# A change to a kernel

A Trainium2 kernel in raw Bass. Each change is traced through the code before it is run; then its result is given, and at the end why.

## The inputs

From the reference program:

~~~python
D_MODEL = 1024
BATCH = 1
SEQ = 2048
DEPTH = 1
PLE_DIM = 256
RWKV_HEADS = 8
RWKV_HEAD_DIM = 64
RWKV_WIDTH = RWKV_HEADS * RWKV_HEAD_DIM
DECAY_LORA = 64
AAA_LORA = 64
MV_LORA = 32
GATE_LORA = 128
LNX_EPS = 64e-5
SWA_Q_HEADS = 8
SWA_KV_HEADS = 2
SWA_HEAD_DIM = 64
SWA_GROUP = SWA_Q_HEADS // SWA_KV_HEADS
SWA_WIDTH = SWA_Q_HEADS * SWA_HEAD_DIM
SWA_KV_WIDTH = SWA_KV_HEADS * SWA_HEAD_DIM
WINDOW = 128
BLOCK = 128
ATTN_SCALE = 1.0 / math.sqrt(SWA_HEAD_DIM)
REL_BUCKETS = 32
REL_MAX_DIST = 128
MIX_WIDTH = RWKV_WIDTH + SWA_WIDTH
D_FF = 4 * D_MODEL
NORM_EPS = 1e-6
RWKV_COLS = 3 * RWKV_WIDTH + DECAY_LORA + AAA_LORA + GATE_LORA
SWA_COLS = SWA_WIDTH + 2 * SWA_KV_WIDTH
IN_COLS = RWKV_COLS + SWA_COLS
kernel_name = "hymba_rwkv7_swa_sink_hybrid"
_drawn_inputs = setup_inputs
def setup_inputs(seed: int = 0) -> dict:
    key = jax.random.key(seed)
    ks = iter(jax.random.split(key, 40))
    f32 = jnp.float32
    def nrm(shape, scale):
        return jax.random.normal(next(ks), shape, f32) * scale
    def gain(shape):
        return 1.0 + nrm(shape, 0.05)
    L, Lm1 = DEPTH, DEPTH - 1
    return {
        "x": nrm((BATCH, SEQ, D_MODEL), 1.0),
        "p": nrm((DEPTH, BATCH, SEQ, PLE_DIM), 1.0),
        "norm_mix_g": gain((L, D_MODEL)),
        "w_in": nrm((L, D_MODEL, IN_COLS), D_MODEL ** -0.5),
        "mu_shift": jax.random.uniform(next(ks), (L, RWKV_COLS), f32),
        "w0": jax.random.uniform(next(ks), (L, RWKV_WIDTH), f32, -5.0, 0.0),
        "w_up": nrm((L, DECAY_LORA, RWKV_WIDTH), 0.1),
        "a0": nrm((L, RWKV_WIDTH), 0.1),
        "a_up": nrm((L, AAA_LORA, RWKV_WIDTH), 0.5 * AAA_LORA ** -0.5),
        "g_up": nrm((L, GATE_LORA, RWKV_WIDTH), GATE_LORA ** -0.5),
        "vres_down": nrm((Lm1, D_MODEL, MV_LORA), D_MODEL ** -0.5),
        "mu_vres": jax.random.uniform(next(ks), (Lm1, MV_LORA), f32),
        "v0": 1.0 + nrm((Lm1, RWKV_WIDTH), 0.1),
        "vres_up": nrm((Lm1, MV_LORA, RWKV_WIDTH), 0.5 * MV_LORA ** -0.5),
        "k_k": 0.85 + nrm((L, RWKV_WIDTH), 0.05),
        "k_a": 1.0 + nrm((L, RWKV_WIDTH), 0.05),
        "r_k": nrm((L, RWKV_HEADS, RWKV_HEAD_DIM), 0.1),
        "lnx_g": gain((L, RWKV_WIDTH)),
        "lnx_b": nrm((L, RWKV_WIDTH), 0.01),
        "sinks": nrm((L, SWA_Q_HEADS), 1.0),
        "rel_bias": nrm((REL_BUCKETS, SWA_Q_HEADS), 0.5),
        "w_out": nrm((L, MIX_WIDTH, D_MODEL), MIX_WIDTH ** -0.5),
        "norm_mlp_g": gain((L, D_MODEL)),
        "w_ff_up": nrm((L, D_MODEL, D_FF), D_MODEL ** -0.5),
        "w_ff_down": nrm((L, D_FF, D_MODEL), D_FF ** -0.5),
        "ple_proj": nrm((L, PLE_DIM, D_MODEL), PLE_DIM ** -0.5),
        "ple_norm_g": gain((L, D_MODEL)),
        "ple_gate": nrm((L, D_MODEL, D_MODEL), D_MODEL ** -0.5),
        "final_norm_g": gain((D_MODEL,)),
    }
def setup_inputs(seed=0):
    import zlib
    import numpy as np
    out = dict(_drawn_inputs(seed))
    spreads = {}
    factors = {'w_up': 3.183,
     'a0': 3.799,
     'k_k': 14.715,
     'k_a': 2.73,
     'lnx_g': 3.455,
     'lnx_b': 30.276,
     'sinks': 8.0,
     'ple_norm_g': 3.36,
     'rel_bias': 3.228}
    for name, (base, spread) in spreads.items():
        noise = np.random.default_rng([zlib.crc32(name.encode()), seed]).standard_normal(out[name].shape)
        drawn = base * np.exp(spread * noise) if base else spread * noise
        out[name] = __import__('jax').numpy.asarray(drawn.astype(out[name].dtype))
    for name, factor in factors.items():
        out[name] = (out[name] * factor).astype(out[name].dtype)
    return out
~~~

## The kernel

This version passes the check below. Parts that the changes do not touch are left out, as marked.

~~~python
from contextlib import ExitStack
import numpy as np
import concourse.bass as bass
from concourse import mybir
F32 = mybir.dt.float32
F32R = mybir.dt.float32r
ALU = mybir.AluOpType
ACT = mybir.ActivationFunctionType
AX = mybir.AxisListType
P = 128
SEQ, D, PLE, FF = 2048, 1024, 256, 4096
DK = D // P
TILES = SEQ // P
HEADS, HD = 8, 64
RW = HEADS * HD
PAIRS = RW // P
# ... lines 17 to 29 left out
SUB = 32
# ... lines 31 to 64 left out
def head_rows():
    f = np.arange(P) // HD
# ... lines 67 to 86 left out
        assert len(self.place) == len(steps)
    def mark(self, step):
        assert self.steps[self.seen % len(self.steps)] == step, (self.steps[self.seen % len(self.steps)], step)
        self.seen += 1
        return self.sem
    def done(self, n, step):
        return self.sem, n * len(self.steps) + self.place[step] + 1
each = lambda s, a, b: [f"{s}{i}_{j}" for i in range(a) for j in range(b)]
upto = lambda s, n: [f"{s}{i}" for i in range(n)]
NORM_PE = upto("turn", 4)
NORM_DVE = [f"{s}{j}" for j in range(TPB) for s in ("inv", "xn")] + upto("lo", DK)
NORM_ACT = [f"{s}{j}" for j in range(TPB) for s in ("ss", "rms")] + upto("hi", DK)
# ... lines 99 to 105 stand in the diff
           "exp0", "esink0", "exp1", "esink1", "att", "y_rms"]
# ... lines 107 to 114 stand in the diff
def per_group(step, tail):
    out = []
    for g in range(HG):
        out += step(g, "up") + (tail if g == HG - 1 else []) + step(g, "down")
    return out
FIN_PE = (each("out", 2, 4) + upto("turn", DK)
          + per_group(lambda g, s: [f"up{g}_{i}" for i in range(8)] if s == "up" else [f"down{g}_{n}_{j}" for n in range(2) for j in range(4)],
                      ["pt"])
          + each("ple", 2, 4) + upto("xt", DK) + each("gate", 2, 4))
FIN_PE.insert(FIN_PE.index("up0_0") + 1, "inv_row")
for _turned, _last in (("turn0", "out1_3"), ("xt0", "ple1_3")):
    FIN_PE.remove(_turned)
    FIN_PE.insert(FIN_PE.index(_last), _turned)
FIN_ACT = (upto("ss0_", 4) + upto("ss1_", 3) + upto("hi", 4) + ["ss1_3"] + [f"hi{k}" for k in range(4, DK)] + ["rms", "inv_row"]
           + per_group(lambda g, s: [f"{s}{g}_{i}" for i in range(8) for s in ("square", "exact")] if s == "up" else [], upto("p_hi", 2))
           + each("e_copy", 2, 4)[:-1] + ["x2_hi0", "e_copy1_3"] + [f"x2_hi{k}" for k in range(1, DK)] + [f"{s}{j}" for s in ("ess", "erms") for j in range(4)]
           + each("sig", 2, 4))
FIN_DVE = (each("out_add", 2, 4) + upto("lo", 4) + ["ss"] + [f"lo{k}" for k in range(4, DK)] + ["inv"]
           + per_group(lambda g, s: [f"{s}{g}_{i}" for i in range(8) for s in ("relu", "h_lo")] if s == "up"
                       else [f"down_add{g}_{n}_{j}" for n in range(2) for j in range(4)], upto("p_lo", 2))
           + upto("x2_lo", DK) + [f"{s}{j}" for j in range(4) for s in ("einv", "e_norm")]
           + [f"{s}{n}_{j}" for n in range(2) for j in range(4) for s in ("gmul", "x_add")])
END_ACT = upto("sum0_", 4) + ["sum1_0", "rms0"] + [f"{s}{j - (s == 'left')}" for j in range(1, 4) for s in ("sum1_", "rms", "left")] + ["left3"]
END_DVE = upto("gained", 4) + ["rest"] + [f"{s}{j}" for j in range(4) for s in ("inv", "right")]
LAST_ACT = upto("fss", 4) + upto("frms", 4)
# ... lines 140 to 164 left out
def whole_program(norm, proj, mix, fin):
    for part in (norm(0), proj(0)):
# ... lines 167 to 178 left out
def finish_layer(nc, x, p, mixT, out, params, consts, ple_g, final_g, w_out, w_up, w_down, w_ple, w_gate, first_block):
# ... lines 180 to 182 left out
    with ExitStack() as ctx:
        sb = lambda n, s, d=F32: ctx.enter_context(nc.sbuf_tensor(n, s, d))
        sem = lambda n: ctx.enter_context(nc.semaphore(n))
        ps = ctx.enter_context(nc.psum_tensor("ps", [P, 8, 512], F32))
# ... lines 187 to 200 left out
        ones = sb("ones", [P, P])
        bias, sink = sb("bias", [P, HEADS, KEYS]), sb("sink", [P, HEADS])
        lora, gup = sb("lora", [P, RW]), sb("gup", [P, RW])
# ... lines 204 to 208 left out
        work = sb("work", [P, 7, RW])
        four = lambda i: work[:, i, :].rearrange("p (f t) -> p f t", f=PAIRS)
        SW, CUM, PINV, KK, AV, KM, T1 = range(7)
# ... lines 212 to 214 left out
        logit = work[:, KK:KM, :].rearrange("p w t -> p (w t)")[:, 0:4 * KEYS].rearrange("p (h t) -> p h t", h=4)
        pt = work[:, KK:T1 + 1, :].rearrange("p w t -> p (w t)")[:, 4 * KEYS:12 * KEYS].rearrange("p (kv j t) -> p kv j t", kv=2, j=PAIRS)
# ... lines 217 to 219 left out
        beta_t, alpha_t, kappa_t, v_t = sb("beta_t", [P, RW]), sb("alpha_t", [P, RW]), sb("kappa_t", [P, RW]), sb("v_t", [P, RW])
        gate, yb, rw = sb("gate", [P, PAIRS, P]), sb("yb", [P, PAIRS, P]), sb("rw", [P, PAIRS, P])
        ends = sb("ends", [P, PAIRS, 2])
        state = sb("state", [P, 2, PAIRS, HD])
# ... lines 224 to 226 left out
        xx = work[:, SW, :].rearrange("p (o q t) -> p o q t", o=2, q=HEADS)
        avt, xt64 = work[:, CUM, :], work[:, PINV, :].rearrange("p (q t) -> p q t", q=HEADS)
        wT = four(KK)
        sa, y, ysq = work[:, AV, :], work[:, KM, :], work[:, T1, :]
# ... lines 231 to 236 left out
        tok64 = lambda c: slice(c * CH, (c + 1) * CH)
        held64 = lambda c, a: tok64(c ^ a)
        four_tiles = [(f, a, c) for f in range(PAIRS) for a, c in ((0, 0), (1, 1), (1, 0), (0, 1))]
        half64 = lambda a: slice(a * HD, (a + 1) * HD)
        sub32 = lambda i: slice(i * SUB, (i + 1) * SUB)
        M0, M1, M2, M3 = 4, 5, 6, 7
# ... lines 243 to 261 left out
        mix_pe, mix_act, mix_dve = (Marks(sem("mix_pe"), MIX_PE), Marks(sem("mix_act"), MIX_ACT),
                                              Marks(sem("mix_dve"), MIX_DVE))
# ... lines 264 to 266 left out
        h_act, h_dve = Marks(sem("h_act"), upto("hi", 4)), Marks(sem("h_dve"), upto("lo", 4))
# ... lines 268 to 291 left out
        with nc.Block() as block:
            @block.sync
            def _(sp):
# ... lines 295 to 312 left out
                def load_qkv(t):
# ... lines 314 to 318 left out
                    if t:
                        sp.wait_ge(*mix_dve.done(t - 1, "v_turn"))
                    for i in range(P // SUB):
                        m0 = 0 if t else P // SUB - i
                        cols = slice(t * P + (i + m0) * SUB, t * P + (i + SEEN) * SUB)
                        sp.dma_start(v_raw[sub32(i), :, m0 * SUB:], zT[ZT - 1, :, cols].rearrange("(b d) t -> d b t", d=SUB)).then_inc(qkv_in, 16)
# ... lines 325 to 328 left out
                def load_v(t):
                    stored_z(t)
                    for i in range(P // SUB):
                        cols = slice(PADC + t * P + i * SUB, PADC + t * P + (i + 1) * SUB)
                        sp.dma_start(kappa_t[sub32(i), :].rearrange("d (b t) -> d b t", t=SUB),
# ... lines 334 to 339 left out
                def norm(b):
# ... lines 341 to 354 left out
                        if b == BLOCKS - 1 and f == 15:
                            load_h(0)
                        yield
                        if b < BLOCKS - 1 and f in (10, 12, 14, 16):
                            yield
                    if b == 0:
                        sp.wait_ge(set_up, 7)
                        load_qkv(0)
                        load_rw(0)
                        load_v(0)
                def mix(t):
                    for step in range(MIX_STEPS):
# ... lines 367 to 373 stand in the diff
                        if step == 18:
                            sp.wait_ge(*mix_act.done(t, "att"))
                            sp.dma_start(mixT[PAIRS:, :, t * P:(t + 1) * P].rearrange("f p t -> p f t"), attT).then_inc(att_stored, 16)
                        if step == 22 and t < TILES - 1:
                            sp.wait_ge(*mix_pe.done(t, "grow1"))
                            load_v(t + 1)
                        if step == 25:
                            sp.wait_ge(*mix_dve.done(t, "rw_gate"))
                            sp.dma_start(mixT[0:PAIRS, :, t * P:(t + 1) * P].rearrange("f p t -> p f t"), rw[:, :, :]).then_inc(rw_stored, 16)
                        yield
                def fin(b):
                    at = 0
# ... lines 386 to 446 left out
                whole_program(norm, proj, mix, fin)
# ... lines 448 to 450 left out
            def _(pe):
                T = nc.tensor
# ... lines 453 to 459 left out
                def norm_round(b, r):
# ... lines 461 to 465 left out
                    for k in (2 * r, 2 * r + 1):
                        for j in range(TPB):
                            mm = T.transpose(ps[:, norm_bank(b, k), j * P:(j + 1) * P], e[:, j, k * P:(k + 1) * P], ident)
                    mm.then_inc(norm_pe.mark(f"turn{r}"), 1)
                def norm(b):
                    pe.wait_ge(ident_in, 16)
                    for j in range(TPB):
                        pe.wait_ge(*norm_dve.done(b, f"xn{j}"))
                        for k in range(DK):
                            mm = T.transpose(ps[:, norm_bank(b, k), j * P:(j + 1) * P], e[:, j, k * P:(k + 1) * P], ident)
# ... lines 476 to 478 left out
                def proj(b):
                    hi, lo = hT[b % 2]
                    for f in range(ZT):
# ... lines 482 to 486 left out
                        if b == 0 and f == 1:
                            pe.wait_ge(ext_in, 32)
                            pe.wait_ge(relb_one, 1)
                            T.matmul(ps[0:HEADS, M0, 0:EXT], relb, oneh, start=True, stop=True).then_inc(ext_ps, 1)
                        dst = ps[:, f % 2, :]
                        for k in range(DK):
# ... lines 493 to 495 left out
                            mm = T.matmul(dst, wh, hi[:, k, :], start=(k == 0), stop=False)
                            if k == 0:
                                mm.then_inc(w_used, 1)
                            T.matmul(dst, wh, lo[:, k, :], start=False, stop=False)
                            mm = T.matmul(dst, wl, hi[:, k, :], start=False, stop=(k == DK - 1))
# ... lines 501 to 507 left out
                def mix(t):
# ... lines 509 to 511 left out
                    def scores(r):
                        for j in (2 * r, 2 * r + 1):
                            for i in range(P // SUB):
                                for kv in range(2):
                                    rows = half64(kv)
                                    mm = T.matmul(ps[sub32(i), M1 + kv, (j % 2) * KEYS:(j % 2 + 1) * KEYS], qT[rows, j, sub32(i)],
                                                  kT[rows, i * SUB:i * SUB + KEYS], start=True, stop=True)
                        mm.then_inc(mix_pe.mark(f"att{r}"), 1)
                    def probs_by_values():
                        for m in range(SEEN):
                            for i in range(P // SUB):
                                for kv in range(2):
                                    mm = T.matmul(ps[half64(kv), M0 + i, 0:P], v_win[sub32(i), m, half64(kv)],
                                                  pt[sub32(i), kv, :, m * SUB:(m + 1) * SUB], start=(m == 0), stop=(m == SEEN - 1))
                        mm.then_inc(mix_pe.mark("pv"), 1)
                    def tokens_major(name, bank, src):
                        for f in range(PAIRS):
                            mm = T.transpose(ps[:, bank, f * P:(f + 1) * P], src[:, f, :], ident)
# ... lines 530 to 535 left out
                    after(mix_act, "sig_g")
                    for f in range(PAIRS):
                        T.matmul(ps[:, M3, f * P:(f + 1) * P], lora[0:HD, f * P:(f + 1) * P], zs[0:HD, 12, :], start=True, stop=True)
                        mm = T.matmul(ps[:, M0, f * P:(f + 1) * P], lora[HD:P, f * P:(f + 1) * P], zs[HD:P, 12, :], start=True, stop=True)
                    mm.then_inc(mix_pe.mark("lora"), 1)
                    for f in range(PAIRS):
                        mm = T.matmul(ps[:, M1, f * P:(f + 1) * P], gup[:, f * P:(f + 1) * P], zs[:, 13, :], start=True, stop=True)
                    mm.then_inc(mix_pe.mark("gate"), 1)
                    after(mix_act, "kk_sq")
                    for f in range(PAIRS):
                        mm = T.matmul(ps[:, M2, 2 * f:2 * f + 2], four(T1)[:, f, :], ones[:, 0:P:HD], start=True, stop=True)
                    mm.then_inc(mix_pe.mark("norm"), 1)
                    yield
                    yield
# ... lines 550 to 564 stand in the diff
                    after(mix_dve, "alpha_t")
                    after(mix_dve, "kappa_t")
                    for g in range(2):
                        for f in (2 * g, 2 * g + 1):
                            for src, at in ((four(AV), 0), (four(KM), 2 * CH)):
                                for a in range(2):
                                    for c in range(2):
                                        at_f = (f % 2) * 4 * CH + at
                                        mm = T.matmul(ps[tok64(c), M0 + 2 * g + a, at_f:at_f + 2 * CH], src[half64(a), f, tok64(c)],
                                                      pp[half64(a), :, f, tok64(c)], start=True, stop=True)
                                    if f % 2 and at:
                                        mm.then_inc(mix_pe.mark(f"score{2 * g + a}"), 1)
                    yield
                    after(mix_dve, "mask0")
# ... lines 579 to 584 stand in the diff
                                      v_t[tok64(c), h * HD:(h + 1) * HD], start=True, stop=True)
                    mm.then_inc(mix_pe.mark("av"), 1)
                    pe.wait_ge(qkv_in, 16 * (2 + P // SUB) * (t + 1))
# ... lines 588 to 596 stand in the diff
                                              xx[sub32(i), 1, q, :], start=True, stop=True)
                        mm.then_inc(mix_pe.mark(f"mz{l}"), 1)
                        if l == 1:
                            after(mix_dve, "logit0")
                            scores(1)
                        yield
                    after(mix_dve, "inv")
                    for h in range(HEADS):
                        a, f = pair(h)
                        q = quad(f, a)
                        for c in range(2):
                            mm = T.matmul(ps[sub32(2 * c + 1), M0, q * SUB:(q + 1) * SUB], bm[sub32(2 * c), h, 0, SUB:], xx[sub32(2 * c), 0, q, :],
# ... lines 609 to 612 left out
                    for q in range(HEADS):
                        for c in range(2):
                            mm = T.matmul(ps[sub32(2 * c), M0, 256 + q * SUB:256 + (q + 1) * SUB], ax[sub32(2 * c + 1), q, :], xx[sub32(2 * c + 1), 1, q, :],
# ... lines 616 to 623 left out
                    after(mix_act, "att")
                    for h in range(HEADS):
                        a, f = pair(h)
                        for c in range(2):
                            T.matmul(ps[half64(a), M0 + c, f * CH:(f + 1) * CH], alpha_t[tok64(c), h * HD:(h + 1) * HD],
                                     xt64[tok64(c), quad(f, a), :], start=True, stop=True)
                    for h in range(HEADS):
                        a, f = pair(h)
                        for c in range(2):
                            mm = T.matmul(ps[tok64(c), M2 + a, f * HD:(f + 1) * HD], xt64[tok64(c), quad(f, a), :], avt[tok64(c), h * HD:(h + 1) * HD],
# ... lines 634 to 636 left out
                    def state_grow(c):
                        for h in range(HEADS):
                            a, f = pair(h)
                            dst = ps[half64(a), M0 + c, f * HD:(f + 1) * HD]
                            mm = T.matmul(dst, beta_t[tok64(c), h * HD:(h + 1) * HD], sa[tok64(c), h * HD:(h + 1) * HD],
# ... lines 642 to 647 left out
                    for h in range(HEADS):
                        a, f = pair(h)
                        mm = T.matmul(ps[tok64(0), M2 + a, f * HD:(f + 1) * HD], wT[half64(a), f, tok64(0)], state[half64(a), 0, f, :],
                                      start=False, stop=(f == PAIRS - 1))
                    mm.then_inc(mix_pe.mark("sa0"), 1)
                    for h in range(HEADS):
                        a, f = pair(h)
                        for c in range(2):
                            T.matmul(ps[half64(a), M0 + c, f * HD:(f + 1) * HD], kappa_t[tok64(c), h * HD:(h + 1) * HD],
                                     v_t[tok64(c), h * HD:(h + 1) * HD], start=(f == 0), stop=False)
# ... lines 658 to 661 left out
                    def into_y(f, a, c, stationary, moving, start, stop):
                        return T.matmul(ps[held64(c, a), M2 + a, (PAIRS + f) * HD:(PAIRS + f + 1) * HD], stationary, moving, start=start, stop=stop)
                    after(mix_dve, "state0")
                    for h in range(HEADS):
                        a, f = pair(h)
                        T.matmul(ps[tok64(1), M2 + a, f * HD:(f + 1) * HD], wT[half64(a), f, tok64(1)], state[half64(a), 1, f, :],
                                 start=False, stop=(f == PAIRS - 1))
                    for f in range(PAIRS):
                        for a, c in ((0, 0), (1, 1), (0, 1), (1, 0)):
                            mm = into_y(f, a, c, pp[half64(a), 1, f, tok64(c)], state[half64(a), c, f, :], f == 0, False)
# ... lines 672 to 676 left out
                    for rows_of, src in ((3, v_t), (1, sa)):
                        for f, a, c in four_tiles:
                            h = 2 * f + a
                            mm = into_y(f, a, c, bm[tok64(c), h, rows_of, :], src[tok64(c), h * HD:(h + 1) * HD], False, rows_of == 1 and f == PAIRS - 1)
# ... lines 681 to 685 left out
                    for f in range(PAIRS):
                        mm = T.transpose(ps[:, M0, f * P:(f + 1) * P], y[:, f * P:(f + 1) * P], ident)
# ... lines 688 to 690 left out
                def fin(b):
# ... lines 692 to 697 left out
                    def by_tokens(s, hi, lo, k0, j, first, final, name, opens):
                        for k in range(2):
                            ah, al = (a[:, k0 + k, j * P:(j + 1) * P] for a in (hi, lo))
                            wh, wl = (w[:, s, k * 512:(k + 1) * 512] for w in (w_hi, w_lo))
                            mm = T.matmul(ps[:, j, :], ah, wh, start=(first and k == 0), stop=False)
                            if opens and k == 0:
                                mm.then_inc(w_used, 1)
                            T.matmul(ps[:, j, :], ah, wl, start=False, stop=False)
                            mm = T.matmul(ps[:, j, :], al, wh, start=False, stop=(final and k == 1))
                        if final:
                            mm.then_inc(fin_pe.mark(name), 1)
                    def turn(name, low, k):
                        if k >= 4:
                            done(fin_dve, f"{low}{(0, 1, 2, 4)[k - 4]}")
                        for j in range(4):
                            mm = T.transpose(ps[:, turn_bank(k), j * P:(j + 1) * P], xr[:, j, k * P:(k + 1) * P], ident)
# ... lines 714 to 734 left out
                    def up_half(s, g, i, half):
                        bank = up_bank(g, i)
                        for k in range(4 * half, 4 * half + 4):
# ... lines 738 to 740 left out
                            mm = T.matmul(ps[:, bank, :], wh, act_hi[:, k, :], start=(k == 0), stop=False)
                            if k == 0:
                                mm.then_inc(w_used, 1)
                            T.matmul(ps[:, bank, :], wh, act_lo[:, k, :], start=False, stop=False)
                            mm = T.matmul(ps[:, bank, :], wl, act_hi[:, k, :], start=False, stop=(k == DK - 1))
# ... lines 746 to 761 left out
                    for g in range(HG):
                        for i in range(8):
# ... lines 764 to 774 left out
                            if g == 0 and i == 0:
                                done(fin_dve, "inv")
                                for j in range(4):
                                    mm = T.transpose(ps[:, 2, j * P:(j + 1) * P], stat[:, 1, j:j + 1].broadcast_to([P, P]), ident)
# ... lines 779 to 845 left out
            def _(act):
# ... lines 847 to 873 left out
                def norm(b):
# ... lines 875 to 883 left out
                def bias_rows(f):
                    if f == 1:
                        act.wait_ge(ext_ps, 1)
                        S.activation(ext, ps[0:HEADS, M0, 0:EXT], ACT.Copy).then_inc(ext_sb, 1)
# ... lines 888 to 926 left out
                def mix(t):
# ... lines 928 to 931 left out
                    def exps(r):
# ... lines 933 to 935 left out
                        o.then_inc(mix_act.mark(f"exp{r}"), 1)
                        S.activation(esink[:, :], gap[:, :], ACT.Exp).then_inc(mix_act.mark(f"esink{r}"), 1)
                    def copy(step, dst, src, made):
                        after(mix_pe, made)
                        S.activation(dst, src, ACT.Copy).then_inc(mix_act.mark(step), 1)
                    for step in range(MIX_STEPS):
                        if step == 0:
                            act.wait_ge(rw_in, 16 * (t + 1))
                            S.activation(zs[0:HD, 12, :], zs[0:HD, 12, :], ACT.Tanh).then_inc(mix_act.mark("tanh"), 1)
                            S.activation(zs[:, 13, :], zs[:, 13, :], ACT.Sigmoid).then_inc(mix_act.mark("sig_g"), 1)
                            after(mix_dve, "kk_raw")
                            S.activation(work[:, T1, :], work[:, KK, :], ACT.Square).then_inc(mix_act.mark("kk_sq"), 1)
                        if step == 1:
                            after(mix_pe, "lora")
                            for name, dst, bank, base in (("sw", SW, M3, "w0"), ("av", AV, M0, "a0")):
                                for f in range(PAIRS):
                                    o = S.activation(four(dst)[:, f, :], ps[:, bank, f * P:(f + 1) * P], ACT.Sigmoid, bias=col(base)[:, f:f + 1])
                                o.then_inc(mix_act.mark(name), 1)
                        if step == 3:
                            after(mix_dve, "cum")
                            S.activation(pp[:, 1, :, :], four(CUM), ACT.Exp, scale=-DECAY).then_inc(mix_act.mark("p_inc"), 1)
                            S.activation(four(PINV), four(CUM), ACT.Exp, scale=DECAY).then_inc(mix_act.mark("p_inv"), 1)
# ... lines 958 to 960 left out
                            S.activation(pp[:, 0, :, :], four(SW), ACT.Exp, scale=-DECAY).then_inc(mix_act.mark("p_exc"), 1)
                            if t:
                                act.wait_ge(*mix_dve.done(t - 1, "rw_gate"))
# ... lines 964 to 966 left out
                        if step == 8:
# ... lines 968 to 972 left out
                            o.then_inc(mix_act.mark("avt"), 1)
# ... lines 974 to 978 left out
                        if step == 22:
                            after(mix_dve, "y_var")
                            S.activation(yvar[:, :], yvar[:, :], ACT.Sqrt, scale=1.0 / HD, bias=lnx_eps[:, 0:1]).then_inc(mix_act.mark("y_rms"), 1)
# ... lines 982 to 1119 left out
                mix_consts = ((ones[:, :], hrows), (sink[:, :], sinks.broadcast_to([P, HEADS])),
                              (lora[0:HD, :], w_lora), (lora[HD:P, :], a_lora), (gup[:, :], g_lora),
# ... lines 1122 to 1124 left out
                whole_program(norm, proj, mix, fin)
# ... lines 1126 to 1135 left out
            def _(dve):
# ... lines 1137 to 1142 left out
                def norm_scale(b, j):
# ... lines 1144 to 1146 left out
                    V.tensor_scalar(e[:, j, :], xr[:, j, :], stat[:, 0, j:j + 1], None, ALU.mult).then_inc(norm_dve.mark(f"xn{j}"), 1)
                def norm_low(b, r):
                    for k in (2 * r, 2 * r + 1):
                        dve.wait_ge(*norm_act.done(b, f"hi{k}"))
                        V.scalar_tensor_tensor(hT[b % 2][1][:, k, :], ps[:, norm_bank(b, k), :], gain_of[0][:, k:k + 1],
                                               hT[b % 2][0][:, k, :].bitcast(F32), ALU.mult, ALU.subtract).then_inc(norm_dve.mark(f"lo{k}"), 1)
                def split_mix(b, c):
                    dve.wait_ge(*h_act.done(b, f"hi{c}"))
                    part = slice(2 * c, 2 * c + 2)
                    V.tensor_tensor(h_lo[:, part, :], h_lo[:, part, :].bitcast(F32), h_hi[:, part, :].bitcast(F32),
                                    ALU.subtract).then_inc(h_dve.mark(f"lo{c}"), 1)
                def norm(b):
# ... lines 1159 to 1164 left out
                    V.tensor_scalar(omka[:, :], col("k_a"), -1.0, 1.0, ALU.mult, ALU.add).then_inc(set_up, 1)
                    yield
                def proj(b):
                    for f in range(ZT):
# ... lines 1169 to 1172 left out
                        if f < RWT:
# ... lines 1174 to 1187 left out
                            V.scalar_tensor_tensor(tmp[:, f % 2, :], tmp[:, f % 2, :], col("mu")[:, f:f + 1], now, ALU.mult, ALU.add).then_inc(
# ... lines 1189 to 1197 left out
                def mix(t):
# ... lines 1199 to 1206 left out
                    def logits(n):
                        after(mix_pe, f"att{n}")
                        for kv in range(2):
                            hs = slice(4 * kv + 2 * n, 4 * kv + 2 * n + 2)
                            o = V.scalar_tensor_tensor(logit[:, 2 * kv:2 * kv + 2, :].rearrange("p h t -> p (h t)"), ps[:, M1 + kv, 0:2 * KEYS], HD ** -0.5,
                                                       bias[:, hs, :].rearrange("p h t -> p (h t)"), ALU.mult, ALU.add)
# ... lines 1213 to 1226 left out
                        V.tensor_scalar(neg[:, :], top[:, :], -1.0, None, ALU.mult).then_inc(mix_dve.mark(f"neg{n}"), 1)
                        V.tensor_tensor(two(gap), of_round, two(top), ALU.subtract).then_inc(mix_dve.mark(f"gap{n}"), 1)
                    def probabilities(n):
                        after(mix_act, f"esink{n}")
# ... lines 1231 to 1234 left out
                        V.tensor_tensor(logit, logit, over(den[:, :], KEYS), ALU.mult).then_inc(mix_dve.mark(f"probs{n}"), 1)
                        own(f"probs{n}")
                        V.transpose(pt[:, :, 2 * n:2 * n + 2, :].rearrange("p kv j t -> p kv (j t)"), logit.rearrange("p (kv j) t -> p kv (j t)", kv=2)).then_inc(mix_dve.mark(f"pt{n}"), 1)
                    def chunk_of_sa(c):
                        after(mix_pe, f"sa{c}")
                        key = knorm[tok64(c), :].rearrange("p (f a) -> p a f", a=2).unsqueeze(3).broadcast_to([CH, 2, PAIRS, HD])
                        V.tensor_tensor(sa[tok64(c), :].rearrange("p (f a v) -> p a f v", a=2, v=HD),
                                        ps[tok64(c), M2:M2 + 2, 0:PAIRS * HD].rearrange("p a (f v) -> p a f v", f=PAIRS), key,
                                        ALU.mult).then_inc(mix_dve.mark(f"sa{c}"), 1)
                    def chunk_of_state(c):
                        after(mix_pe, f"grow{c}")
                        V.tensor_tensor(grow, ps[:, M0 + c, 0:PAIRS * HD].rearrange("p (f v) -> p f v", f=PAIRS), state[:, c, :, :],
                                        ALU.add).then_inc(mix_dve.mark(f"grow{c}"), 1)
                        own(f"grow{c}")
                        V.tensor_tensor(state[:, 1 - c, :, :], grow, ends[:, :, c:c + 1].broadcast_to([P, PAIRS, HD]), ALU.mult).then_inc(
                            mix_dve.mark(f"state{c}"), 1)
                    y3 = y.rearrange("p (h v) -> p h v", h=HEADS)
                    y_ps = ps[:, M2:M2 + 2, PAIRS * HD:].rearrange("p a (f v) -> p f a v", f=PAIRS)
                    k = zs[:, 4:8, :]
                    for step in range(MIX_STEPS):
                        if step == 0:
                            dve.wait_ge(rw_in, 16 * (t + 1))
                            V.tensor_tensor(four(KK), k, over(col("k_k"), P), ALU.mult).then_inc(mix_dve.mark("kk_raw"), 1)
                        if step == 2:
                            after(mix_act, "sw")
                            for f in range(PAIRS):
                                o = V.tensor_tensor_scan(four(CUM)[:, f, :], cst("chunk_start"), four(SW)[:, f, :], 0.0, ALU.mult, ALU.add)
                            o.then_inc(mix_dve.mark("cum"), 1)
                            after(mix_act, "av")
                            for f in range(PAIRS):
                                o = V.tensor_scalar(four(KM)[:, f, :], four(AV)[:, f, :], col("k_a")[:, f:f + 1], omka[:, f:f + 1], ALU.mult, ALU.add)
                            o.then_inc(mix_dve.mark("ascale"), 1)
                            after(mix_pe, "norm")
                            V.tensor_scalar(knorm[:, :], ps[:, M2, 0:HEADS], 1e-24, None, ALU.max).then_inc(mix_dve.mark("kk_max"), 1)
                            own("kk_max")
                            V.reciprocal(knorm[:, :], knorm[:, :]).then_inc(mix_dve.mark("kk_inv"), 1)
                        if step == 3:
                            own("cum")
                            V.tensor_tensor(four(SW), four(CUM), four(SW), ALU.subtract).then_inc(mix_dve.mark("cumx"), 1)
                            own("ascale")
                            V.tensor_tensor(four(KM), k, four(KM), ALU.mult).then_inc(mix_dve.mark("kmod"), 1)
                            own("kk_raw")
                            V.tensor_tensor(four(AV), four(KK), four(AV), ALU.mult).then_inc(mix_dve.mark("kka"), 1)
# ... lines 1278 to 1280 left out
                            V.transpose(v_t[:, :], kappa_t[:, :]).then_inc(mix_dve.mark("v_t"), 1)
                        if step == 4:
                            after(mix_act, "p_exc")
                            V.scalar_tensor_tensor(pp[:, 0, :, :], four(KK), -1.0, pp[:, 0, :, :], ALU.mult, ALU.mult).then_inc(mix_dve.mark("alpha"), 1)
                            after(mix_dve, "kka")
                            V.tensor_tensor(four(AV), four(AV), four(PINV), ALU.mult).then_inc(mix_dve.mark("beta"), 1)
                            own("alpha")
                            for f in range(PAIRS):
                                o = V.scalar_tensor_tensor(four(KK)[:, f, :], four(KM)[:, f, :], col("r_k")[:, f:f + 1], r[:, f, :], ALU.mult, ALU.mult)
                            o.then_inc(mix_dve.mark("rk"), 1)
                            own("rk")
                            V.tensor_tensor(four(KM), four(KM), four(PINV), ALU.mult).then_inc(mix_dve.mark("kappa"), 1)
                        if step == 5:
                            V.tensor_copy(ends[:, :, :], pp[:, 1, :, :].rearrange("p f (c t) -> p f c t", c=2)[:, :, :, CH - 1]).then_inc(
                                mix_dve.mark("ends"), 1)
# ... lines 1296 to 1305 stand in the diff
                            own("v_t")
                            V.tensor_copy(kappa_t[:, :], ps[:, M3, :]).then_inc(mix_dve.mark("kappa_t"), 1)
                        if step == 7:
                            for n in range(4):
                                after(mix_pe, f"score{n}")
                                h0 = 4 * (n // 2) + n % 2
                                V.tensor_tensor(bm[:, h0:h0 + 3:2, :, :].rearrange("p h a t -> p h (a t)"),
                                                ps[:, M0 + n, :].rearrange("p (h x) -> p h x", h=2),
                                                cst("score_mask").unsqueeze(1).broadcast_to([P, 2, 4 * CH]), ALU.mult).then_inc(mix_dve.mark(f"mask{n}"), 1)
                        if step == 8:
                            own("mask3")
                            own("kk_inv")
                            for i in range(4):
                                at = (i % 2) * SUB
                                o = V.tensor_tensor(xx[sub32(i), 1, :, :].rearrange("p (a f) t -> p f a t", a=2),
                                                    bm[sub32(i), :, 0, at:at + SUB].rearrange("p (f a) t -> p f a t", a=2),
                                                    over(knorm[sub32(i), :], SUB).rearrange("p (f a) t -> p f a t", a=2), ALU.mult)
                            o.then_inc(mix_dve.mark("init"), 1)
                        if 8 <= step < 8 + LEVELS:
                            l = step - 8
                            if l:
                                after(mix_pe, f"mz{l - 1}")
                                V.tensor_tensor(xx[:, 1, :, :], ps[:, M0, ((l - 1) % 2) * 256:((l - 1) % 2) * 256 + 256].rearrange("p (q t) -> p q t", q=HEADS), xx[:, 1, :, :],
                                                ALU.add).then_inc(mix_dve.mark(f"z{l}"), 1)
                            own(f"z{l}" if l else "init")
                            V.tensor_tensor(xx[:, 0, :, :], xx[:, 1, :, :],
                                            cst("level_mask")[:, l * SUB:(l + 1) * SUB].unsqueeze(1).broadcast_to([P, HEADS, SUB]),
                                            ALU.mult).then_inc(mix_dve.mark(f"up{l}"), 1)
# ... lines 1334 to 1339 stand in the diff
                        if step == 9:
                            dve.wait_ge(qkv_in, 16 * (2 + P // SUB) * (t + 1))
                            if t:
                                dve.wait_ge(*mix_pe.done(t - 1, "pv"))
                            V.transpose(v_win[:, :, :].rearrange("p m (b d) -> p m b d", d=SUB), v_raw[:, :, :].rearrange("p b (m t) -> p m b t", t=SUB)).then_inc(
                                mix_dve.mark("v_turn"), 1)
                        if step == 10:
                            probabilities(0)
                        if step == 11:
                            own("pt0")
                            logits(1)
                        if step == 8 + LEVELS:
                            after(mix_pe, f"mz{LEVELS - 1}")
                            V.tensor_tensor(xx[:, 1, :, :], ps[:, M0, 0:256].rearrange("p (q t) -> p q t", q=HEADS), xx[:, 1, :, :],
                                            ALU.add).then_inc(mix_dve.mark(f"z{LEVELS}"), 1)
# ... lines 1355 to 1361 left out
                            V.tensor_tensor(xt64.rearrange("p q (h t) -> p q h t", h=2), xx[:, 1, :, :].unsqueeze(2).broadcast_to([P, HEADS, 2, SUB]),
                                            cst("half_sel").rearrange("p (h t) -> p h t", h=2).unsqueeze(1).broadcast_to([P, HEADS, 2, SUB]),
                                            ALU.mult).then_inc(mix_dve.mark("xt64"), 1)
                        if step == 14:
                            after(mix_pe, "q")
                            for c in range(2):
                                rows = sub32(2 * c + 1)
                                o = V.tensor_copy(ax[rows, :, :], ps[rows, M0, 0:256].rearrange("p (q t) -> p q t", q=HEADS))
# ... lines 1370 to 1372 left out
                        if step == 15:
                            after(mix_pe, "b")
                            own("xt64")
                            for c in range(2):
                                rows = sub32(2 * c)
                                o = V.tensor_copy(xt64[rows, :, SUB:], ps[rows, M0, 256:512].rearrange("p (q t) -> p q t", q=HEADS))
                            o.then_inc(mix_dve.mark("b"), 1)
                        if step == 17:
                            after(mix_pe, "uw")
                            V.tensor_copy(wT.rearrange("p f (c t) -> p c f t", c=2),
                                          ps[:, M0:M0 + 2, 0:256].rearrange("p c (f t) -> p c f t", f=PAIRS)).then_inc(mix_dve.mark("wT"), 1)
# ... lines 1384 to 1389 left out
                        if step == 21:
# ... lines 1391 to 1393 left out
                            V.tensor_scalar(ysum[:, :], ysum[:, :], 1.0 / HD, None, ALU.mult).then_inc(mix_dve.mark("y_mean"), 1)
                            own("y_mean")
                            of_head = lambda rows, a: (ps[rows, M2 + a, PAIRS * HD:].rearrange("p (f v) -> p f v", f=PAIRS),
                                                       over(ysum[rows, :].rearrange("p (f a) -> p a f", a=2)[:, a], HD))
                            y_head = y.rearrange("p (f a v) -> p a f v", a=2, v=HD)
                            V.tensor_tensor(y_head[:, 0], *of_head(slice(0, P), 0), ALU.subtract)
# ... lines 1400 to 1403 left out
                            V.tensor_tensor(ysq, y, y, ALU.mult).then_inc(mix_dve.mark("y_sq"), 1)
# ... lines 1405 to 1408 left out
                        if step == 23:
                            after(mix_act, "y_rms")
                            V.reciprocal(yvar[:, :], yvar[:, :]).then_inc(mix_dve.mark("y_inv"), 1)
                            own("y_inv")
                            V.tensor_tensor(y3, y3, over(yvar[:, :], HD), ALU.mult).then_inc(mix_dve.mark("y_norm"), 1)
                        if step == 24:
                            after(mix_pe, "out")
                            dve.wait_ge(rw_stored, 16 * t) if t else None
                            for f in range(PAIRS):
                                o = V.tensor_scalar(rw[:, f, :], ps[:, M0, f * P:(f + 1) * P], ln[:, 0, f:f + 1], ln[:, 1, f:f + 1], ALU.mult, ALU.add)
                            o.then_inc(mix_dve.mark("rw"), 1)
                            own("rw")
                            V.tensor_tensor(rw[:, :, :], rw[:, :, :], yb[:, :, :], ALU.add).then_inc(mix_dve.mark("rw_yb"), 1)
                            own("rw_yb")
                            after(mix_act, "gate")
                            V.tensor_tensor(rw[:, :, :], rw[:, :, :], gate[:, :, :], ALU.mult).then_inc(mix_dve.mark("rw_gate"), 1)
                        yield
                def fin(b):
                    done = lambda marks, step: dve.wait_ge(*marks.done(b, step))
                    half = lambda n: slice(n * 512, (n + 1) * 512)
# ... lines 1429 to 1447 left out
                    for r in range(4):
# ... lines 1449 to 1451 left out
                        for k in (2 * r, 2 * r + 1):
                            done(fin_act, f"hi{k}")
                            V.scalar_tensor_tensor(act_lo[:, k, :], ps[:, turn_bank(k), :], gain_of[1][:, k:k + 1], act_hi[:, k, :].bitcast(F32),
                                                   ALU.mult, ALU.subtract).then_inc(fin_dve.mark(f"lo{k}"), 1)
# ... lines 1456 to 1458 left out
                    for g in range(HG):
                        for i in range(8):
# ... lines 1461 to 1465 left out
                            V.scalar_tensor_tensor(tmp[:, i % 2, :], ps[:, up_bank(g, i), :], 0.0, inv_row, ALU.max, ALU.mult).then_inc(
# ... lines 1467 to 1497 left out
                    for i in range(8):
                        chunk()
                        yield
                        if i == 1:
                            dve.wait_ge(gain_in, 16 * (2 * b + 1))
                            for j in range(4):
# ... lines 1504 to 1506 left out
                                V.scalar_tensor_tensor(e[:, j, :], e[:, j, :], stat[:, 2, j:j + 1], gain, ALU.mult, ALU.mult).then_inc(
# ... lines 1508 to 1511 left out
                        if b == BLOCKS - 1 and i == 5:
                            dve.wait_ge(gain_in, 16 * (2 * b + 2))
                            for j in range(4):
                                done(fin_dve, f"x_add0_{j}")
                                V.tensor_tensor(xr[:, j, 0:512], e[:, j, 0:512], gain[:, 0:512], ALU.mult).then_inc(end_dve.mark(f"gained{j}"), 1)
                        if b == BLOCKS - 1 and i == 6:
                            dve.wait_ge(*end_act.done(0, "sum0_3"))
                            V.tensor_scalar(stat[:, 5, :], stat[:, 3, :], 1.0 / D, NORM_EPS, ALU.mult, ALU.add).then_inc(end_dve.mark("rest"), 1)
                        if i % 4 == 3:
                            n = i // 4
                            for j in range(4):
                                done(fin_act, f"sig{n}_{j}")
                                done(fin_dve, f"e_norm{j}")
                                V.tensor_tensor(e[:, j, half(n)], tmp[:, j % 2, :], e[:, j, half(n)], ALU.mult).then_inc(fin_dve.mark(f"gmul{n}_{j}"), 1)
# ... lines 1526 to 1528 left out
                def last_scale(b, j):
# ... lines 1530 to 1533 left out
                    V.scalar_tensor_tensor(e[:, j, :], e[:, j, :], stat[:, 3, j:j + 1], gain, ALU.mult, ALU.mult).then_inc(
# ... lines 1535 to 1543 left out
                for j in range(TPB):
# ... lines 1545 to 1547 left out
                    V.scalar_tensor_tensor(e[:, j, 512:], e[:, j, 512:], stat[:, 3, j:j + 1], gain[:, 512:], ALU.mult, ALU.mult).then_inc(
                        end_dve.mark(f"right{j}"), 1)
def pack(inputs):
# ... lines 1551 to 1554 left out
    rows = np.concatenate([np.arange(RW), RW + q])
# ... lines 1556 to 1599 left out
~~~

## The check

Each version is built for the chip and then run in the instruction-level simulator with its race detector on. The run must end, and the outputs must be finite and agree with the reference within bounds. A version can fail by a data race, a semaphore race, a deadlock, NaN or inf, wrong values, a read of memory that it has not written, or a refusal by the build. The simulator fills memory that was never written with NaN and refuses most reads of bytes that still belong to an earlier tile.

## Change 1, to the kernel above

~~~diff
--- before.py
+++ after.py
@@ -99,7 +99,7 @@
 PROJ_PE = upto("z", ZT)
 PROJ_ACT = upto("copy", ZT)
 PROJ_DVE = [f"{s}{f}" for f in range(RWT) for s in ("first", "diff", "zs", "keep")]
-MIX_PE = (["lora", "gate", "norm", "bonus", "beta", "alpha", "kappa"] + upto("score", 4) + ["av", "att0", "mz0", "mz1", "att1",
+MIX_PE = (["lora", "gate", "norm", "beta", "alpha", "kappa"] + upto("score", 4) + ["bonus", "av", "att0", "mz0", "mz1", "att1",
            "mz2", "mz3", "mz4", "q", "b", "pv", "uw",
            "sa0", "grow0", "sa1", "grow1", "y", "out"])
 MIX_ACT = ["tanh", "sig_g", "kk_sq", "sw", "av", "p_inc", "p_inv", "p_exc", "gate", "beta_t", "avt",
@@ -107,8 +107,8 @@
 logits_of = lambda n: [f"{s}{n}" for s in ("logit", "max", "top", "neg", "gap")]
 probs_of = lambda n: [f"{s}{n}" for s in ("den", "inv", "probs", "pt")]
 level_of = lambda l: [f"{s}{l}" for s in ("z", "up", "m")]
-MIX_DVE = (["kk_raw", "cum", "ascale", "kk_max", "kk_inv", "cumx", "kmod", "kka", "v_t", "alpha", "beta", "rk", "kappa", "ends", "rho", "yb", "alpha_t", "kappa_t"]
-           + upto("mask", 4) + ["init", "up0", "m0", "corner"] + logits_of(0) + level_of(1) + ["v_turn"] + level_of(2) + probs_of(0) + level_of(3) + logits_of(1)
+MIX_DVE = (["kk_raw", "cum", "ascale", "kk_max", "kk_inv", "cumx", "kmod", "kka", "v_t", "alpha", "beta", "rk", "kappa", "ends", "rho", "alpha_t", "kappa_t"]
+           + upto("mask", 4) + ["init", "up0", "m0", "yb", "corner"] + logits_of(0) + level_of(1) + ["v_turn"] + level_of(2) + probs_of(0) + level_of(3) + logits_of(1)
            + level_of(4) + [f"z{LEVELS}", "inv_t", "inv", "xt64", "q"] + probs_of(1)
            + ["b", "wT", "sa0", "grow0", "state0", "sa1", "y_sum", "y_mean", "y", "y_sq", "grow1", "state1", "y_var", "y_inv", "y_norm", "rw", "rw_yb", "rw_gate"])
 MIX_STEPS = 26
@@ -367,7 +367,7 @@
                         if step == 13 and t < TILES - 1:
                             sp.wait_ge(*mix_pe.done(t, "att1"))
                             load_qkv(t + 1)
-                        if step == 8 and t < TILES - 1:
+                        if step == 9 and t < TILES - 1:
                             sp.wait_ge(*mix_pe.done(t, "gate"))
                             sp.wait_ge(*mix_dve.done(t, "yb"))
                             load_rw(t + 1)
@@ -550,15 +550,13 @@
                     yield
                     yield
                     after(mix_act, "gate")
-                    after(mix_dve, "rk")
-                    T.matmul(ps[:, M0, :], ones[:, :], work[:, KK, :], start=True, stop=True).then_inc(mix_pe.mark("bonus"), 1)
+                    after(mix_dve, "beta")
                     tokens_major("beta", M1, four(AV))
                     tokens_major("alpha", M2, pp[:, 0, :, :])
                     after(mix_dve, "kappa")
                     tokens_major("kappa", M3, four(KM))
                     yield
                     yield
-                    after(mix_dve, "yb")
                     after(mix_dve, "rho")
                     after(mix_dve, "v_t")
                     after(mix_act, "beta_t")
@@ -579,6 +577,11 @@
                     after(mix_dve, "mask1")
                     after(mix_dve, "mask2")
                     after(mix_dve, "mask3")
+                    for n in range(2):
+                        for a in range(2):
+                            mm = T.matmul(ps[half64(a ^ n), M3 if n else M0, PAIRS * HD:], ones[half64(a), half64(a)],
+                                          work[half64(a), KK, n * PAIRS * HD:(n + 1) * PAIRS * HD], start=True, stop=True)
+                    mm.then_inc(mix_pe.mark("bonus"), 1)
                     for f, a, c in four_tiles:
                         h = 2 * f + a
                         mm = T.matmul(ps[held64(c, a), M3 if a else M0, f * HD:(f + 1) * HD], bm[tok64(c), h, 2, :],
@@ -588,9 +591,7 @@
                     scores(0)
                     yield
                     for l in range(LEVELS):
-                        if l == 0:
-                            after(mix_act, "avt")
-                        after(mix_dve, f"m{l}")
+                        after(mix_dve, f"m{l}" if l else "yb")
                         for q in range(HEADS):
                             for i in range(4):
                                 mm = T.matmul(ps[sub32(i), M0, (l % 2) * 256 + q * SUB:(l % 2) * 256 + (q + 1) * SUB], ax[sub32(i), q, :],
@@ -1296,10 +1297,6 @@
                             own("ends")
                             V.tensor_tensor(pp[:, 1, :, :], r, pp[:, 1, :, :], ALU.mult).then_inc(mix_dve.mark("rho"), 1)
                         if step == 6:
-                            after(mix_pe, "bonus")
-                            if t:
-                                dve.wait_ge(*mix_dve.done(t - 1, "rw_gate"))
-                            V.tensor_tensor(yb[:, :, :], ps[:, M0, :].rearrange("p (f t) -> p f t", f=PAIRS), v, ALU.mult).then_inc(mix_dve.mark("yb"), 1)
                             after(mix_pe, "alpha")
                             V.tensor_copy(alpha_t[:, :], ps[:, M2, :]).then_inc(mix_dve.mark("alpha_t"), 1)
                             after(mix_pe, "kappa")
@@ -1334,6 +1331,15 @@
                             own(f"up{l}")
                             V.transpose(ax.rearrange("p q t -> p (q t)"), xx[:, 0, :, :].rearrange("p q t -> p (q t)")).then_inc(mix_dve.mark(f"m{l}"), 1)
                         if step == 8:
+                            after(mix_pe, "bonus")
+                            after(mix_act, "avt")
+                            if t:
+                                dve.wait_ge(*mix_dve.done(t - 1, "rw_gate"))
+                            bonus = lambda rows, n: ps[rows, M3 if n else M0, PAIRS * HD:].rearrange("p (f t) -> p f t", t=P)
+                            V.tensor_tensor(yb[:, 0:2, :], bonus(slice(0, P), 0), v[:, 0:2, :], ALU.mult)
+                            for a in range(2):
+                                o = V.tensor_tensor(yb[half64(a), 2:4, :], bonus(half64(1 - a), 1), v[half64(a), 2:4, :], ALU.mult)
+                            o.then_inc(mix_dve.mark("yb"), 1)
                             own("init")
                             V.tensor_tensor(bm[:, :, 0, SUB:], bm[:, :, 0, SUB:], over(knorm[:, :], SUB), ALU.mult).then_inc(mix_dve.mark("corner"), 1)
                             logits(0)
~~~

### Trace

1. Hunks in order.
- MIX_PE: "bonus" moves from before "beta" to between "score3" and "av".
- MIX_DVE: "yb" moves to between "m0" and "corner".
- SP: `load_rw(t + 1)` moves from step 8 to 9, same waits.
- PE: the bonus matmul into all of M0 and `after(mix_dve, "rk")` go; `after(mix_dve, "beta")` comes.
- PE: `after(mix_dve, "yb")` before the scores goes.
- PE: four bonus matmuls into M0 and M3, columns 256:512, before "av".
- PE: at l=0 the wait on ACT "avt" becomes a wait on DVE "yb"; the wait on "m0" goes.
- DVE: the yb block leaves step 6.
- DVE: a new yb block in step 8, reading M0 and M3, columns 256:512.

2. Do marks match the lists? PE order: norm, beta, alpha, kappa, score0..3, bonus, av, att0, mz0. Only the last of the four matmuls carries the increment; the Trainium skill, "TensorE: Matmul & The Clock Gate", states that matmuls end in program order. DVE step 8: init, up0, m0, yb (one increment), corner, logits(0). List lengths are unchanged, so `n * len(steps) + place + 1` holds for t=0, 7 and 15. Both match.

3. Deadlock? DVE yb waits on PE "bonus" and ACT "avt". Bonus needs mask0..3 from step 7. The step-8 ACT body is left out; the "av" matmuls before `avt` need only the masks. `scores(0)` needs `qkv_in` and precedes mz0; `logits(0)` comes after yb and waits on att0, issued before PE's yb wait. SP waits on yb at step 9. No cycle appears.

4. Removed waits.
- "rk": the new bonus reads `work[:, KK, :]`; rk precedes mask3 in MIX_DVE and the bonus follows `after(mix_dve, "mask3")`. `four(AV)` is covered by the new "beta" wait. `tokens_major("alpha")` reads `pp[:, 0]`, written at "alpha", a lower count than "beta". Covered.
- "yb" before the scores guarded M0 against the old yb reader, which is gone. The previous M0 reader, ACT "av", precedes "beta_t", still awaited. `alpha_t` and `kappa_t` waits remain for M2, M3.
- "m0" and "avt" at l=0: yb has a higher count than m0, and yb itself waits on avt. Transitively ordered.

5. Is KK overwritten before the bonus reads it? `logit` starts at slot KK and covers 4*KEYS elements. `logits(0)` writes it after `after(mix_pe, "att0")`, and att0 follows bonus on PE. `pt` and `wT` are written later still. Closed by that wait.

6. Values. `ones` is loaded from `hrows`; `head_rows` uses `np.arange(P) // HD`, and the old full matmul gave per-head sums broadcast over 64 partitions, so `ones[half64(a), half64(a)]` is the 64x64 diagonal block. Moving slice: n=0 columns 0:256 (f=0,1), n=1 columns 256:512 (f=2,3). Outputs:
- n=0, a=0: M0, partitions 0:64, row tile 0.
- n=0, a=1: M0, partitions 64:128, row tile 64.
- n=1, a=0: M3, partitions 64:128, row tile 0.
- n=1, a=1: M3, partitions 0:64, row tile 64.
DVE reads `bonus(slice(0, P), 0)` for f 0:2 directly, and `bonus(half64(1 - a), 1)` for head half a, undoing `a ^ n`. Shapes [64, 2, 128] agree. The PSUM input starts on another quadrant than `v`, as the printed `held64` reads also require; only one input is PSUM, one SBUF, so the two-SBUF-input rule is not touched. Values agree.

7. Row tiles in one bank. The bonus pairs in each bank sit on disjoint quadrants. Then "av" follows in `four_tiles` order, output `held64(c, a)`, row tile c:
- (a0,c0): M0, 0:64, row 0.
- (a1,c1): M3, 0:64, row 64.
- (a1,c0): M3, 64:128, row 0.
- (a0,c1): M0, 64:128, row 64.
Each bank and half keeps the same row tile as the bonus used. Do different row tiles meet on one bank and quadrant? No: the `a ^ n` swap matches `held64`. The Trainium skill, "PSUM — Partial Sum Buffer", measures the collision per bank and quadrant. Against the earlier score matmuls, the mask waits lie between.

8. Does "av" destroy the bonus? Av writes columns 0:256 (f*64, f up to 3); `start=True` clears written-bits, not data, and the bonus has finished accumulating. Data in 256:512 stays. In M0, mz0 writes 0:256 and mz1 256:512, both after yb. Safe.

9. Bank collisions of yb with other engines. yb reads M0 and M3 after "avt"; av is complete provided avt waits on it (that line is left out). `scores(0)` writes M1, M2 only. mz0 waits on yb. During the bonus write, DVE init, up0, m0 touch SBUF only, and mask0 and mask3 finished reading M0, M3. ACT reads at step 8 are left out; they follow av, which follows bonus. Next writes to M3 (`pv`, `uw`) come after mz0. No pair overlaps.

10. Effect of changed written-bits in M3 and M0. M3 columns 256:512 now have bits set, then cleared by av, whose matmuls have `start=True`, which is printed. Later `start=False` groups, such as sa0 in M2+a columns 0:256 and `into_y` with start at f == 0, are preceded by `pv` and `uw` writes that are unchanged. Bit state at those points is as before.

11. yb and v in SBUF. The write to `yb` keeps the `rw_gate` wait of t-1 (absent at t=0). The three tensor_tensor ops write disjoint parts; the increment sits on the last. Readers wait on counts: `rw_yb` follows `own("rw")`, a far higher count. `v` is read at yb; `load_rw(t + 1)` still waits on yb before overwriting `zs`. Are the first two ops covered by the count? They carry no increment, the same form as the f-loops; any later mark on the in-order DVE queue follows them, and SP, PE and DVE all wait on the "yb" count or higher. The move to step 9 shifts one load in SP's order; interleaved SP parts are left out, and `rw_in` consumers wait at step 0 of t+1.

12. Late avt wait on DVE. `xx`, `ax` writes (init, up0, m0) come before it as before; `corner` writes `bm[:, :, 0, SUB:]` after `own("init")`, later than before, and av reads `bm[..., 2, :]`. No new conflict.

13. Weighing. No printed line gives a race, cycle, wrong value or illegal operand. The riskiest new access is the yb read of M0 and M3 beside the av results and ahead of mz0; `after(mix_act, "avt")` and `after(mix_dve, f"m{l}" if l else "yb")` close it. The residual risk is the row-tile sharing of a bank, closed by `half64(a ^ n)`. The forecast is a pass.

Verdict before the run: it passes the check (chance of passing: 82 in 100).

### Result

The version passed the check.

## Why change 1 passed

A near version failed with a data race:

~~~text
PsumBankConflict: PSUM bank conflict (core 0): DVE READ(ps) and the earlier Activation READ(ps) both use PSUM bank 4, partitions 0-31, and nothing orders them: the earlier instruction is Activation instruction #134 and engine DVE is only synchronized with Activation instructions through #133.
Prior Instruction I-21486 : ACT Activation wait:S[mix_pe]>=12 out=[dt.float32@work_set+512:[[3584, 128], [128, 4], [1, 64]]] in=[dt.float32@ps_set+2048:[[4096, 128], [1, 256]], 0, 1, 0] func=ActivationFunctionType.Copy 
[cut]
~~~

From that version to this one (the hunks that bear on the fault; 2 others are left out):

~~~diff
--- before.py
+++ after.py
@@ -592,9 +592,5 @@
                     yield
                     for l in range(LEVELS):
-                        if l == 0:
-                            after(mix_act, "avt")
-                        if l == 1:
-                            after(mix_dve, "yb")
-                        after(mix_dve, f"m{l}")
+                        after(mix_dve, f"m{l}" if l else "yb")
                         for q in range(HEADS):
                             for i in range(4):
@@ -1336,8 +1332,6 @@
                             V.transpose(ax.rearrange("p q t -> p (q t)"), xx[:, 0, :, :].rearrange("p q t -> p (q t)")).then_inc(mix_dve.mark(f"m{l}"), 1)
                         if step == 8:
-                            own("init")
-                            V.tensor_tensor(bm[:, :, 0, SUB:], bm[:, :, 0, SUB:], over(knorm[:, :], SUB), ALU.mult).then_inc(mix_dve.mark("corner"), 1)
-                            logits(0)
                             after(mix_pe, "bonus")
+                            after(mix_act, "avt")
                             if t:
                                 dve.wait_ge(*mix_dve.done(t - 1, "rw_gate"))
~~~

The weak place is the new `yb` read of M0 and M3. The bonus lies in columns 256:512; the `av` results lie in 0:256 of the same banks, and ScalarE copies them out for "avt". The Trainium skill, "PSUM — Partial Sum Buffer", gives the rule: two engines on one bank and quadrant collide, two readers and disjoint columns included. The message applies the same rule.

The near version lacked `after(mix_act, "avt")` before `yb`. I-21486 waits on `mix_pe>=12`, the place of "av", reads 256 columns at `ps_set+2048` (bank 4, M0) and writes `work_set+512` (CUM, `avt`). The DVE reader is not named; it is likely the read of `bonus(slice(0, P), 0)`. There only TensorE waited on "avt", before "mz0" (14), while DVE had waited on "bonus" (11) and "att0" (13), both earlier.

Here DVE waits on "avt" itself. `after(mix_dve, f"m{l}" if l else "yb")` then holds mz0's write to M0 behind `yb`, and through its count behind "m0" and "avt". The near version waited on "yb" only at `l == 1`, which likely left mz0 unordered against `yb` too; no message shows that.

In the original kernel `yb` read M0 before the scores, and PE's `after(mix_dve, "yb")` held the score matmuls behind that read.

The trace in hindsight. The forecast was right. Steps 9 and 13 decided it by naming `after(mix_act, "avt")` and the "yb" wait at l=0. One clause was false: step 6 speaks of "the printed `held64` reads", but every printed use of `held64` is a matmul output.

Step 9 treated the "avt" wait mainly as proof that av had finished; the near run shows it also separates two readers of bank 4. Steps 3 and 9 rested on the left-out ScalarE body; the message's `mix_pe>=12` confirms that the copy waits on "av". Step 6 leaned on reads of `held64` rows that are left out, step 11 on left-out SP parts; the pass settles both for the check. Step 7's two row tiles in one bank on different quadrants were not run on a chip; the PSUM page's vendor quote forbids sharing per bank.

To carry over. When a change packs a new result into free columns of a PSUM bank, list every engine that touches that bank and quadrant in the window, readers included, and find a wait that orders each pair. A wait held by TensorE orders VectorE only if VectorE waits, directly or through another engine, on a TensorE mark that comes after it.
